# A change to a kernel

A Trainium2 kernel in raw Bass. Each change is traced through the code before it is run; then its result is given, and at the end why.

## The inputs

From the reference program:

~~~python
D_MODEL = 1024
BATCH = 1
SEQ = 2048
DEPTH = 1
DEC_BATCH = 8
DEC_SEQ = 4
PAST_LEN = 16384
PAGE_SIZE = 128
M_HEADS = 4
M_QK_DIM = 64
M_V_DIM = 128
M_WIDTH = M_HEADS * M_V_DIM
M_CHUNK = 128
FORGET_BIAS = 3.0
A_HEADS = 8
A_KV_HEADS = 2
A_GROUP = A_HEADS // A_KV_HEADS
A_HEAD_DIM = 64
A_WIDTH = A_HEADS * A_HEAD_DIM
WINDOW = 128
ROPE_THETA = 10000.0
D_FF = 2816
CONV_W = 3
EPS = 1e-6
SPLIT_SIZES = (M_HEADS * M_QK_DIM, M_HEADS * M_QK_DIM, M_WIDTH, M_WIDTH, M_HEADS, M_HEADS,
               A_WIDTH, A_KV_HEADS * A_HEAD_DIM, A_KV_HEADS * A_HEAD_DIM, 2 * D_MODEL)
D_IN_PROJ = sum(SPLIT_SIZES)
kernel_name = "hybrid_mlstm_swa_convffn_step"
F32 = jnp.float32
_drawn_inputs = setup_inputs
def setup_inputs(seed: int = 0) -> dict:
    key = jax.random.key(seed)
    ks = jax.random.split(key, 24)
    nrm = jax.random.normal
    D = D_MODEL
    return {
        "x_prompt": nrm(ks[0], (BATCH, SEQ, D), F32),
        "x_sample": nrm(ks[1], (DEC_BATCH, DEC_SEQ, D), F32),
        "state_mlstm_C": 0.5 * nrm(ks[2], (DEPTH, DEC_BATCH, M_HEADS, M_QK_DIM, M_V_DIM), F32),
        "state_mlstm_n": 0.5 * nrm(ks[3], (DEPTH, DEC_BATCH, M_HEADS, M_QK_DIM), F32),
        "state_mlstm_m": nrm(ks[4], (DEPTH, DEC_BATCH, M_HEADS), F32),
        "cache_swa_k": nrm(ks[5], (DEPTH, DEC_BATCH, WINDOW, A_KV_HEADS, A_HEAD_DIM), F32),
        "cache_swa_v": nrm(ks[6], (DEPTH, DEC_BATCH, WINDOW, A_KV_HEADS, A_HEAD_DIM), F32),
        "state_ffn_conv": nrm(ks[7], (DEPTH, DEC_BATCH, CONV_W - 1, 2 * D_FF), F32),
        "g_mix": 1.0 + 0.05 * nrm(ks[8], (DEPTH, D), F32),
        "w_in": nrm(ks[9], (DEPTH, D, D_IN_PROJ), F32) * D ** -0.5,
        "b_igate": 0.1 * nrm(ks[10], (DEPTH, M_HEADS), F32),
        "b_fgate": FORGET_BIAS + 0.5 * nrm(ks[11], (DEPTH, M_HEADS), F32),
        "g_mhead": 1.0 + 0.05 * nrm(ks[12], (DEPTH, M_HEADS, M_V_DIM), F32),
        "a_sinks": 0.5 * nrm(ks[13], (DEPTH, A_KV_HEADS, A_GROUP), F32),
        "w_a": nrm(ks[14], (DEPTH, M_WIDTH, D), F32) * M_WIDTH ** -0.5,
        "w_b": nrm(ks[15], (DEPTH, A_WIDTH, D), F32) * A_WIDTH ** -0.5,
        "w_out": nrm(ks[16], (DEPTH, D, D), F32) * D ** -0.5,
        "g_ffn": 1.0 + 0.05 * nrm(ks[17], (DEPTH, D), F32),
        "w_up": nrm(ks[18], (DEPTH, D, 2 * D_FF), F32) * D ** -0.5,
        "w_conv": nrm(ks[19], (DEPTH, CONV_W, 2 * D_FF), F32) * CONV_W ** -0.5,
        "b_conv": 0.02 * nrm(ks[20], (DEPTH, 2 * D_FF), F32),
        "w_down": nrm(ks[21], (DEPTH, D_FF, D), F32) * D_FF ** -0.5,
        "g_final": 1.0 + 0.05 * nrm(ks[22], (D,), F32),
    }
def setup_inputs(seed=0):
    import zlib
    import numpy as np
    out = dict(_drawn_inputs(seed))
    spreads = {}
    factors = {'g_mhead': 3.567, 'a_sinks': 122.508, 'b_conv': 3.761}
    for name, (base, spread) in spreads.items():
        noise = np.random.default_rng([zlib.crc32(name.encode()), seed]).standard_normal(out[name].shape)
        drawn = base * np.exp(spread * noise) if base else spread * noise
        out[name] = __import__('jax').numpy.asarray(drawn.astype(out[name].dtype))
    for name, factor in factors.items():
        out[name] = (out[name] * factor).astype(out[name].dtype)
    return out
~~~

## The kernel

This version passes the check below. Parts that the changes do not touch are left out, as marked.

~~~python
import math
from contextlib import ExitStack
import concourse.bass as bass
from concourse import mybir
F32 = mybir.dt.float32
F32R = mybir.dt.float32r
ALU = mybir.AluOpType
ACT = mybir.ActivationFunctionType
AX = mybir.AxisListType
P = 128
D = 1024
KT = D // P
# ... lines 13 to 23 left out
EPS = 1e-6
# ... lines 25 to 28 left out
def constants():
# ... lines 30 to 36 left out
    parts["ones"] = np.ones((P, P))
# ... lines 38 to 59 left out
ROWS = [(0, C_QK, 512), (512, C_MV, 512), (1024, C_AQ, 512), (1536, C_AK, 264)]
# ... lines 61 to 63 left out
SAMPLE = GROUP_A
# ... lines 65 to 67 left out
def project_phase(nc, a, scratch, ctx, ev, sb, pb, next_ev):
    def wait(engine, name, count):
        if not (isinstance(count, int) and count <= 0):
            engine.wait_ge(ev(name), count)
# ... lines 72 to 74 left out
    low, high = scratch["low"], scratch["high"]
    k8 = lambda t: t.rearrange("p (k c) -> p k c", k=KT)
    ident, ones = high[:, 8720:8848], high[:, 8848:8976]
    gmix = sb("a_gmix", [P, KT])
    half = sb("a_half", [P, 1])
    raw = [k8(low[:, 2112 * i:2112 * i + 2112]) for i in range(WRAWS)]
    wh, wl = sb("a_wh", [P, KT, WROW], F32R), sb("a_wl", [P, KT, WROW], F32R)
    xt = [k8(high[:, 1024 * i:1024 * i + 1024]) for i in range(2)]
    xn = [k8(high[:, 2048 + 1024 * i:3072 + 1024 * i]) for i in range(2)]
    xsq = k8(high[:, 4096:5120])
    xh = [sb(f"a_xh{i}", [P, KT, P], F32R) for i in range(GROUP_A)]
    xl = [sb(f"a_xl{i}", [P, KT, P], F32R) for i in range(GROUP_A)]
    ssum, rdiag = high[:, 8976:9104], high[:, 9104:9232]
    rvar, rtok = sb("a_rvar", [P, 1]), sb("a_rtok", [P, 1])
    assert (CHUNKS % GROUP_A) < 2
    out = [high[:, 5120 + WROW * i:5120 + WROW * i + WROW] for i in range(2)] + [sb("a_out2", [P, WROW])]
    pp = [pb(f"a_pp{i}", [P, 512]) for i in range(4)]
    pst, prb = pb("a_pst", [P, 512]), pb("a_prb", [P, 512])
    xs, blank = sb("a_xs", [P, KT, SAMP]), low[:, 6400:6625]
    sout = [low[:, 6400:6528], low[:, 6528:6656], high[:, 9232:9360], sb("a_sout", [P, 66])[:]]
    samp_ps = pb("a_samp", [P, 512])
    G = GROUP_A
    slot = lambda n: n if n < G else (n - 1) % G
    use = lambda n: 0 if n < G else (n - 1) // G
    prior = lambda n: n - 4 if n < 2 * G + 1 else n - 3
    first = [(n, j) for j in range(G) for n in range(G - 1)] + [(G - 1, j) for j in range(G)] + [(n, j) for j in range(G, NP) for n in range(G)]
    order = [(n, PIECES[j][0], PIECES[j][2], j + 1) for n, j in first] + [(n, c, w, NP) for n in range(G + 1, N) for c, _, w in ROWS]
    place = {u[0:2]: i for i, u in enumerate(order)}
    last_of = lambda n: max(i for i, u in enumerate(order) if u[0] == n) + 1
    later = range(GROUP_A + 2, N)
    end = len(first)
    sum_at = {2: 2, 7: SAMPLE, end - 6: G + 1, **{place[n - 1, ROWS[0][0]]: n for n in later}}
# ... lines 107 to 112 left out
    def _(sp):
# ... lines 114 to 126 left out
        sp.dma_start(ones[:], a["consts"][:, CAT["ones"][0]:CAT["ones"][1]]).then_inc(ev("cst_in"), 16)
# ... lines 128 to 140 left out
        def sample_rows_out():
            sp.wait_ge(ev("samp_read"), len(ROWS))
            for r, (c0, w) in enumerate(samp_rows):
# ... lines 144 to 146 left out
        def ahead():
# ... lines 148 to 150 left out
            sp.dma_start(low[:, 0:KT * TB].rearrange("p (k t) -> p k t", k=KT), xns[:, :, 0:TB]).then_inc(next_ev("gx_in"), 16)
            for u in range(GRAWS):
                at = KT * TB + KT * P * u
                sp.dma_start(k8(low[:, at:at + KT * P]), a["w_mix"][:, :, C_MO + P * u:C_MO + P * u + P]
# ... lines 155 to 193 left out
    def _(pe):
        def norm_sum(n):
# ... lines 196 to 199 left out
            pe.matmul(pst[:, 0:1], ssum[:], ones[:, 0:1], start=True, stop=True).then_inc(ev("st_done"), 1)
        def norm_rows(n):
# ... lines 202 to 205 left out
            pe.matmul(prb[:, 0:P], ones[:], rdiag[:], start=True, stop=True).then_inc(ev("rb_done"), 1)
        def sample_row(r):
# ... lines 208 to 211 left out
            part = lambda j: (2 * r + j // 2, w * (j % 2)) if r < 3 else (2 * r, w * j)
            for j in range(4):
                s = part(j)[0]
                wait(pe, f"w_again{s % WRAWS}", 16 * (s // WRAWS + 1))
            for k in range(KT):
                for j in range(4):
                    s, c = part(j)
# ... lines 219 to 225 left out
        for i, (n, c0, w, pieces) in enumerate(order):
# ... lines 227 to 234 left out
            norm_sum(sum_at.get(i, N))
# ... lines 236 to 239 left out
    def _(act):
# ... lines 241 to 246 left out
        def x_high(n):
# ... lines 248 to 250 left out
            if n == SAMPLE:
                act.activation(xs[:, 0:4, :], xn[n % 2][:, 0:4, 0:SAMP], ACT.Copy).then_inc(ev("x_hi"), 1)
                return
            wait(act, "proj", last_of(prior(n)) if n > G else 0)
            act.activation(xh[slot(n)][:], xn[n % 2][:], ACT.Copy).then_inc(ev("x_hi"), 1)
        def w_high(j):
# ... lines 257 to 260 left out
            act.activation(wh[:, :, c0:c0 + w], raw[j % WRAWS][:, :, 0:w], ACT.Copy).then_inc(ev("w_hi"), 1)
# ... lines 262 to 269 left out
        for i, (n, c0, w, pieces) in enumerate(order):
# ... lines 271 to 281 left out
            act.activation(out[slot(n)][:, c0:c0 + w], pp[i % 4][:, 0:w], ACT.Copy).then_inc(ev("pp_read"), 1)
            if i in samp_at:
# ... lines 284 to 286 left out
                act.activation(sout[r], samp_ps[:, 0:samp_rows[r][1]], ACT.Copy).then_inc(ev("samp_read"), 1)
    @block.vector
    def _(dve):
        def reduce(n):
# ... lines 291 to 293 left out
            wait(dve, "st_done", n)
            dve.tensor_reduce(ssum[:], xsq[:].rearrange("p k t -> p t k"), AX.X, ALU.add).then_inc(ev("ssum_ready"), 1)
        def variance(n):
            if n >= N:
                return
            wait(dve, "st_done", n + 1)
            wait(dve, "rtok_ready", n)
            dve.tensor_scalar(rvar[:], pst[:, 0:1], 1.0 / D, EPS, ALU.mult, ALU.add).then_inc(ev("rvar_ready"), 1)
        def normed(n):
# ... lines 303 to 308 left out
            dve.tensor_tensor(xn[n % 2][:], xt[n % 2][:], prb[:, None, 0:P].to_broadcast([P, KT, P]), ALU.mult
                              ).then_inc(ev("xn_ready"), 1)
        def x_low(n):
# ... lines 312 to 318 left out
            dve.tensor_tensor(xl[slot(n)][:], xn[n % 2][:], xh[slot(n)][:].bitcast(F32), ALU.subtract).then_inc(ev("x_lo"), 1)
        def w_low(j):
# ... lines 321 to 324 left out
            dve.tensor_tensor(wl[:, :, c0:c0 + w], raw[j % WRAWS][:, :, 0:w], wh[:, :, c0:c0 + w].bitcast(F32), ALU.subtract
# ... lines 326 to 357 left out
    def _(pool):
# ... lines 359 to 361 left out
        for n in range(N):
            q = n % 2
            wait(pool, "xsq_ready", n + 1)
            pool.tensor_tensor(xt[q][:], xt[q][:], gmix[:, :, None].to_broadcast([P, KT, P]), ALU.mult
# ... lines 366 to 370 left out
            pool.tensor_tensor(rdiag[:], ident[:], rtok[:].to_broadcast([P, P]), ALU.mult).then_inc(ev("rdiag_ready"), 1)
            if n == 2:
                pool.memset(blank, 0.0).then_inc(ev("blank"), 1)
SPANS = 5
TB = (SEQ + SAMP) // SPANS
MO = 4
SGN = MO + 2 * KT
# ... lines 378 to 394 left out
def mixer_phase(nc, a, scratch, ctx, ev, sb, pb, next_ev):
    def wait(engine, name, count):
        if not (isinstance(count, int) and count <= 0):
            engine.wait_ge(ev(name), count)
    N, S = CHUNKS + 1, 1
# ... lines 400 to 402 left out
    low, high = scratch["low"], scratch["high"]
    at = [0]
    def part(shape):
        w = math.prod(shape)
        at[0] += w
        t = high[:, at[0] - w:at[0]]
# ... lines 409 to 460 left out
    kc = part([SEQS, P])
    vc = part([SEQS, KVH, HD])
    kct = part([SEQS, P])
    cs = part([2, SEQS, DA])
    qbz = part([2, SEQS * (SAMP + STEPS)])
    aqp = sb("aqp", [P, P])
    decs = sb("decs", [P, 2 * SEQS])
    raw = [low[:, KT * TB + KT * P * i:KT * TB + KT * P * i + KT * P] for i in range(GRAWS)]
    wh = [sb(f"gwh{i}", [P, KT * P], F32R) for i in range(GWS)]
    wl = [sb(f"gwl{i}", [P, KT * P], F32R) for i in range(GWS)]
    xs = low[:, 0:KT * TB]
# ... lines 472 to 475 left out
    aqz, ptn = part([SEQS * (P + 16)]), part([512])
    kwm = part([MH, SEQS, DK])
# ... lines 478 to 488 left out
    def bc(ap, shape):
        return ap.to_broadcast(shape)
    block = ctx.enter_context(nc.Block())
    def rows_ready(engine, n):
        engine.wait_ge(ev(f"rows_in{(n - 1) % 2}"), 64 * ((n + 1) // 2))
    def cupped(engine, n):
        if n == S:
            engine.wait_ge(ev("cup_s"), SEQS)
        else:
            wait(engine, "cup", n - 1)
    decays = [am, dx]
    def hh_stored(engine, n, q):
        wait(engine, f"hh_out{q}", 16 * ((n + 1) // 2) if n > 0 else 0)
    @block.sync
    def _(sp):
# ... lines 504 to 530 left out
        def unit_load(u):
# ... lines 532 to 536 left out
            if i < MO:
                sp.dma_start(dst.rearrange("p (k c) -> p k c", k=KT), a["w_mix"][:, :, C_MO + P * i:C_MO + P * i + P]
                             ).then_inc(ev(f"gw_in{u % GRAWS}"), 16)
            else:
                sp.dma_start(dst, a["w_gate"][(i - MO) // 2, (i - MO) % 2]).then_inc(ev(f"gw_in{u % GRAWS}"), 16)
# ... lines 542 to 592 left out
        def ahead():
# ... lines 594 to 601 left out
            sp.dma_start(gated, sgs[0, 0:MO].rearrange("f p t -> p f t")).then_inc(next_ev("sgm_in"), 16)
            sp.dma_start(ghd, a["g_mhead"].rearrange("(k p) -> p k", p=P), allow_slow_non_contiguous=True).then_inc(next_ev("ghd_in"), 16)
            for j in range(2):
                sp.dma_start(heads[:, MO * j:MO * j + MO], hhs[:, MO * j:MO * j + MO, 0:TB]).then_inc(next_ev(f"hh_in{j}"), 16)
# ... lines 606 to 608 left out
            for j in range(2):
                sp.dma_start(gates[j], sgs[0, MO + j]).then_inc(next_ev("sg_first0"), 16)
# ... lines 611 to 643 left out
    def unit_act(act, u):
# ... lines 645 to 648 left out
        act.activation(kept(u), pp[:, u % 2, 0:TB], ACT.Copy).then_inc(ev("g_read"), 1)
    def span_high(act, b, h):
        act.wait_ge(ev("gx_in"), 16 * (b + 1))
        wait(act, "gmm", 2 * SGN * b - 1 + h if b else 0)
        for k in range(KT // 2 * h, KT // 2 * (h + 1)):
            act.activation(xh[:, k, :], xst[:, k, :], ACT.Copy).then_inc(ev("gx_hi"), 1)
    def unit_high(act, u):
# ... lines 656 to 659 left out
        act.activation(wh[u % GWS][:], raw[u % GRAWS], ACT.Copy).then_inc(ev("gw_hi"), 1)
    def unit_low(dve, u):
# ... lines 662 to 664 left out
        dve.tensor_tensor(wl[u % GWS][:], raw[u % GRAWS], wh[u % GWS][:].bitcast(F32), ALU.subtract
                          ).then_inc(ev("gw_lo"), 1)
    def unit_x(dve, u, h):
        if u < GUNITS and u % SGN == 0:
            for k in range(KT // 2 * h, KT // 2 * (h + 1)):
                wait(dve, "gx_hi", KT * (u // SGN) + k + 1)
                dve.tensor_tensor(xl[:, k, :], xst[:, k, :], xh[:, k, :].bitcast(F32), ALU.subtract
# ... lines 672 to 684 left out
    def units_dve(dve, n, k):
        for i, (u, h) in enumerate(PLACES[n][k]):
# ... lines 687 to 724 left out
    def gates_log_dve(dve):
        dve.wait_ge(ev("gl_ready"), 1)
        dve.wait_ge(ev("gm_ready"), 1)
        dve.tensor_tensor(gm[:], gm[:], gn[:], ALU.subtract).then_inc(ev("lf_ready"), 1)
    def gates_sum_dve(dve):
# ... lines 730 to 732 left out
        dve.tensor_tensor(acall[:], gz[:, :, 0:4], b, ALU.subtract).then_inc(ev("acall_ready"), 1)
        dve.wait_ge(ev("ball_ready"), 1)
        dve.wait_ge(ev("acall_ready"), 1)
    def gates_act(act):
# ... lines 737 to 739 left out
        act.activation(gn[:], gn[:], ACT.Ln, bias=1.0).then_inc(ev("gl_ready"), 1)
# ... lines 741 to 827 left out
    def run_dve_all(dve):
# ... lines 829 to 833 left out
        dve.tensor_tensor(exall[:, 0], m0s, cmx[:], ALU.subtract)
        dve.scalar_tensor_tensor(exall[:, 1], ball[:, 0:CHUNKS, :], -1.0, cmx[:], ALU.mult, ALU.subtract)
        dve.tensor_tensor(exall[:, 2], acall[:, 0:CHUNKS, :], mlall[:], ALU.subtract)
        dve.tensor_tensor(exall[:, 3], m0s, mlall[:], ALU.subtract).then_inc(ev("exall_ready"), 1)
# ... lines 838 to 842 left out
    def run_act_all(act):
# ... lines 844 to 847 left out
        act.activation(decall[0:DK], exall[0:DK, 3, :, 0:4:2], ACT.Copy)
        act.activation(decall[DK:P], exall[DK:P, 3, :, 1:4:2], ACT.Copy).then_inc(ev("decall_ready"), 1)
    def run_act_out(act):
        act.wait_ge(ev("nmt_tr"), 1)
        act.activation(run[0][0:W4, 0:P], p3[0:W4, 0:P], ACT.Copy).then_inc(ev("nmt_ready"), 1)
    def mix_pe_a(pe, n, q):
# ... lines 854 to 856 left out
        pe.matmul(p3[:], K("ones"), adiag[:].rearrange("p h s -> p (h s)"), start=True, stop=True
# ... lines 858 to 960 left out
    def mix_dve_max(dve, n, q, mask="mask_s"):
# ... lines 962 to 974 left out
        dve.tensor_tensor(ex[:, 0:4], m0[:], bm[:, 4:8], ALU.subtract)
        dve.scalar_tensor_tensor(ex[:, 4:8], bm[:, 0:4], -1.0, bm[:, 4:8], ALU.mult, ALU.subtract
# ... lines 977 to 991 left out
    def mix_dve_last(dve, n, q):
# ... lines 993 to 995 left out
        dve.tensor_tensor(wx[:, 0:4], acall[:, row_of(n), :], P_LAST[:, 4:8], ALU.subtract)
        dve.tensor_tensor(wx[:, 4:8], m0[:], P_LAST[:, 4:8], ALU.subtract).then_inc(ev("wx_ready"), 1)
# ... lines 998 to 1001 left out
    def mix_dve_sm(dve, n, q, i):
# ... lines 1003 to 1014 left out
        dve.tensor_tensor(pair(sk[i][:]), sinks(i), pair(smx[i][:]), ALU.subtract).then_inc(ev("sk_ready"), 1)
    def mix_dve_pn(dve, n, q, i):
# ... lines 1017 to 1019 left out
        dve.reciprocal(srd[i][:], sden[i][:]).then_inc(ev("srd_ready"), 1)
# ... lines 1021 to 1034 left out
    def mix_dve_h(dve, n, q):
# ... lines 1036 to 1046 left out
        dve.reciprocal(rd[:], dn[:]).then_inc(ev("rd_ready"), 1)
# ... lines 1048 to 1051 left out
    def mix_dve_h2(dve, n, q):
# ... lines 1053 to 1055 left out
        dve.tensor_scalar(hv[:], hv[:], 1.0 / DV, EPS, ALU.mult, ALU.add).then_inc(ev("hv2_ready"), 1)
# ... lines 1057 to 1067 left out
    def mix_act_tr(act, n, q):
        wait(act, "aq_tr", n)
        wait(act, "sc_done", 2 * n - 2)
        act.activation(aqs[:] if n == S else aqt[:], p45[:, 1, :].rearrange("p (a b) -> p a b", a=4), ACT.Copy).then_inc(ev("aqt_ready"), 1)
        wait(act, "k_tr", n)
        act.activation(kts[:] if n == S else ktr[:, q, :], P_KT, ACT.Copy).then_inc(ev("kt_ready"), 1)
        wait(act, "qk_tr", n)
        wait(act, "inter_done", n - 1)
        act.activation(qkt[:], p45[:, 0, :].rearrange("p (a b) -> p a b", a=4), ACT.Copy).then_inc(ev("qkt_ready"), 1)
    def mix_dve_low(dve, n, q):
        wait(dve, "aqt_ready", n)
        wait(dve, "sc_done", 2 * n - 2)
        dve.tensor_tensor(aql[:], p45[:, 1, :].rearrange("p (a b) -> p a b", a=4), aqt[:].bitcast(F32), ALU.subtract
                          ).then_inc(ev("aql_ready"), 1)
        wait(dve, "kt_ready", n)
        dve.tensor_tensor(ktl[:, q, :], P_KT, ktr[:, q, :].bitcast(F32), ALU.subtract).then_inc(ev("ktl_ready"), 1)
    def mix_act_dx(act, n, q):
        wait(act, "ex_ready", n)
        wait(act, "sb_ready", n - 1)
        for h in range(MH):
            ins = act.activation(dx[:, h, :], am[:, h, :], ACT.Exp, bias=nmx[:, h:h + 1])
# ... lines 1089 to 1092 left out
    def mix_act_decay(act, n, q):
        wait(act, "masked", n - S)
        for h in range(MH):
            ins = act.activation(decays[q][:, h, :], decays[q][:, h, :], ACT.Exp, bias=acall[:, row_of(n), h:h + 1])
# ... lines 1097 to 1101 left out
    def mix_act_p(act, n, q, i):
# ... lines 1103 to 1105 left out
        for x in range(AG):
            ins = act.activation(sm[i][:, x, :], sm[i][:, x, :], ACT.Exp, bias=snm[i][:, x:x + 1],
                                 accum_out=sum_[i][:, x:x + 1])
        ins.then_inc(ev("p_ready"), 1)
    def mix_act_pt(act, n, q, i):
        wait(act, "p_tr", 2 * n - 1 + i)
        wait(act, "pv_done", 2 * n - 2 + i)
        act.activation(pt[:], p45[:].rearrange("p a (b c) -> p (a b) c", b=4), ACT.Copy).then_inc(ev("pt_ready"), 1)
    def mix_act_st(act, n, q):
        wait(act, "s_tr", n)
        wait(act, "intra_done", n - 1)
        act.activation(st[:], p3[:].rearrange("p (a b) -> p a b", a=4), ACT.Copy).then_inc(ev("st_ready"), 1)
    def mix_act_hm(act, n, q):
        wait(act, "hm_tr", n)
        hh_stored(act, n - 2, q)
        act.activation(ht[q][:, 0:4, :], p3[:].rearrange("p (a b) -> p a b", a=4), ACT.Copy).then_inc(ev("hmt_ready"), 1)
    def mix_act_ha(act, n, q, i):
        wait(act, "pv_done", 2 * n - 1 + i)
        hh_stored(act, n - 2, q)
        act.activation(blocks(ht[q])[:, :, i, :], P_PV.rearrange("p (g t) -> p g t", g=KVH), ACT.Copy
                       ).then_inc(ev("hat_ready"), 1)
    def mix_pool_v(pool, n, q):
        rows_ready(pool, n)
        wait(pool, "pv_done", 2 * n - 2)
        pool.tensor_tensor(var[:, q], ar[q][:, 640:768].rearrange("p (h d) -> p h d", h=KVH), bc(K("ones")[:, 0:1, None], [P, KVH, HD]), ALU.mult).then_inc(ev("vr_ready"), 1)
# ... lines 1131 to 1153 left out
    def samp_act_kc(act):
        act.wait_ge(ev("kc_tr"), 1)
        act.activation(kct, p45[:].rearrange("p a (b c) -> p (a b) c", b=4), ACT.Copy).then_inc(ev("kct_ready"), 1)
# ... lines 1157 to 1179 left out
    def samp_dve_sm(dve):
# ... lines 1181 to 1192 left out
        dve.tensor_tensor(k[:, 0:KVH], sinkr[:], x[:, 0:KVH], ALU.subtract).then_inc(ev("sk_ready"), 2)
    def samp_act_p(act):
        wait(act, "sk_ready", 2 * S - 1)
        act.activation(ske[0][:, 0:KVH], sk[0][:, 0:KVH], ACT.Exp)
        for g in range(KVH):
            t = sm[0][:].rearrange("p a b -> p (a b)")[:, g * (P + SAMP):(g + 1) * (P + SAMP)]
            ins = act.activation(t, t, ACT.Exp, bias=snm[0][:, g:g + 1], accum_out=sum_[0][:, g:g + 1])
        ins.then_inc(ev("p_ready"), 2)
    def samp_dve_pn(dve):
# ... lines 1202 to 1205 left out
        dve.reciprocal(srd[0][:, 0:KVH], sden[0][:, 0:KVH]).then_inc(ev("srd_ready"), 2)
# ... lines 1207 to 1215 left out
    def samp_act_pt(act):
        wait(act, "p_tr", 2 * S - 1)
        act.activation(ptn[0:SAMP, 256:512], p45[0:SAMP, 0, 256:512], ACT.Copy)
        act.activation(ptn[:, 0:256], p45[:, 0, 0:256], ACT.Copy).then_inc(ev("pt_ready"), 2)
# ... lines 1220 to 1237 left out
    def samp_act_ha(act):
        wait(act, "pv_done", 2 * S)
        hh_stored(act, S - 2, 0)
        for g in range(KVH):
            for i in range(2):
                src = P_PV[:, 64 * g:64 * g + 64].rearrange("p (b i t) -> p b i t", b=SEQS, i=2)[:, :, i, :]
                ins = act.activation(ht[0][:, 4 + 2 * g + i, 0:SAMP].rearrange("p (b t) -> p b t", b=SEQS), src, ACT.Copy)
# ... lines 1245 to 1298 left out
    def gated_dve(dve):
# ... lines 1300 to 1303 left out
        for k in range(MO):
# ... lines 1305 to 1528 left out
PT = SEQ // BLOCKS
BS = SEQS // BLOCKS
T = PT + BS * STEPS
GT, GROUPS = 6, 3
LAST = FT - GT * GROUPS
SPANS = 5
TB = (SEQ + SAMP) // SPANS
END = SPANS - 1
WEND = TB - SAMP
UW = 2 + WEND + SEQS * (2 + STEPS)
PARTS = (LAST,) + (GT,) * GROUPS
BEGIN = [sum(PARTS[:p]) for p in range(len(PARTS) + 1)]
TILE = list(range(GT * GROUPS, FT)) + list(range(GT * GROUPS))
RAWS, WS, PSB, SGS = 3, 3, 6, 3
MO = 4
SGN = MO + 2 * KT
FILL = 2
def halves(b):
    t0, t1 = TB * b, min(TB * b + TB, SEQ)
    out = []
    for h in range(BLOCKS):
        lo, hi = max(t0, h * PT), min(t1, h * PT + PT)
        if lo < hi:
            out.append((h, lo - h * PT, hi - h * PT, lo - t0))
    if b == END:
        out += [(h, PT, T, WEND + h * BS * STEPS) for h in range(BLOCKS)]
    return out
def plan():
    units = [("branch", 0, i) for i in range(KT)] + [("out", 0, i) for i in range(KT)]
    held = []
    for b in range(SPANS):
        more = [("branch", b + 1, i) for i in range(KT)] + [("out", b + 1, i) for i in range(KT)] if b < END else []
# ... lines 1561 to 1564 left out
        for p in range(len(PARTS)):
            stop = BEGIN[p + 1] + (p + 1 < len(PARTS))
# ... lines 1567 to 1569 left out
            mine, more = more[:share], more[share:]
            if p + 1 == len(PARTS):
                units += mine + held
                mine = []
            for o in range(KT):
                if b == END and p + 2 == len(PARTS) and o >= KT // 2:
# ... lines 1576 to 1578 left out
                if mine and (o % 2 == 1 or len(mine) > 7 - o):
                    units.append(mine.pop(0))
            units += mine
    return units
def part_of(r):
    return next(p for p in range(len(PARTS)) if r < BEGIN[p + 1])
PLAN = plan()
AT = {u: v for v, u in enumerate(PLAN)}
# ... lines 1587 to 1591 left out
def tiles_of(kind, i):
    return KT if kind != "down" else PARTS[i // KT]
def norm1_at(b):
    return 0 if b == 0 else 2 * b - 1
def final_at(b):
    return 2 * b + 2 if b < END else 2 * SPANS - 1
def ahead_of_ffn(scratch):
    high, at = scratch["high"], RAWS * KT * P
    tile = lambda x, k: high[:, x:x + k * TB].rearrange("p (k t) -> p k t", k=k)
    return ([high[:, KT * P * i:KT * P * i + KT * P] for i in range(RAWS)], tile(at, MO), tile(at + MO * TB, KT),
            [high[:, AHEAD_G + TB * j:AHEAD_G + TB * j + TB] for j in range(2)], scratch["ghd"][:])
CONV = 4 * (UW + TB)
AHEAD_G = RAWS * KT * P + MO * TB + max(CONV, KT * TB)
HIGH = 9424
def ffn_phase(nc, a, scratch, ctx, ev, sb, pb, next_ev):
    def wait(engine, name, count):
        if not (isinstance(count, int) and count <= 0):
            engine.wait_ge(ev(name), count)
    hhs, sgs = scratch["mixed"], scratch["gates"]
    ones = sb("f_ones", [P, P])
    eps, spare = sb("f_eps", [P, 1]), sb("f_spare", [P, 1])
    gffn, gfin = sb("f_gffn", [P, KT]), sb("f_gfin", [P, KT])
    raw, sgm, heads, gates0, ghd = ahead_of_ffn(scratch)
    low, high = scratch["low"], scratch["high"]
# ... lines 1616 to 1618 left out
    wh = [sb(f"f_wh{i}", [P, KT * P], F32R) for i in range(WS)]
    wl = [sb(f"f_wl{i}", [P, KT * P], F32R) for i in range(WS)]
    xh, xl = sb("f_xh", [P, KT, TB], F32R), sb("f_xl", [P, KT, TB], F32R)
    hh, hl = sb("f_hh", [P, KT, TB], F32R), sb("f_hl", [P, KT, TB], F32R)
    mh, ml = sb("f_mh", [P, KT, TB], F32R), sb("f_ml", [P, KT, TB], F32R)
    gh, gl = sb("f_gh", [P, GT, TB], F32R), sb("f_gl", [P, GT, TB], F32R)
    xres = [low[:, KT * TB * i:KT * TB * (i + 1)].rearrange("p (k t) -> p k t", k=KT) for i in range(2)]
    conv = AHEAD_G - max(CONV, KT * TB)
    u = [[high[:, conv + UW * (2 * i + s):conv + UW * (2 * i + s + 1)] for s in range(2)] for i in range(2)]
    conv += 4 * UW
# ... lines 1629 to 1634 stand in the diff
            return [xres[1][:, 2 * o - 6 + s, :] for s in range(2)]
        return [t[:] for t in sgi[(o % 7 if b == 0 else KT * (b - 1) + o) % SGS]]
    def gate_event(b, o):
        n = KT * (b - 1) + o
        return (f"sg_first{o}", 32) if b == 0 else (f"sg_in{n % SGS}", 32 * (n // SGS + 1))
    head_of = lambda b, k: heads[:, k, :] if b == 0 else hl[:, k, :].bitcast(F32)
    ps = [pb(f"f_ps{i}", [P, 512]) for i in range(PSB)]
    stp = pb("f_st", [P, 512])
    block = ctx.enter_context(nc.Block())
    def samp(t):
        return t[:, 2 + WEND:UW].rearrange("p (s j) -> p s j", s=SEQS)
    def shifted(b, flat, t, j):
        w = WEND if b == END else TB
        out = [(flat[:, 0:w], t[:, j:j + w])]
        if b == END:
            out.append((flat[:, WEND:TB].rearrange("p (s j) -> p s j", s=SEQS), samp(t)[:, :, j:j + STEPS]))
        return out
    def by_half(t, j):
        return t[:, 2 + WEND:UW].rearrange("p (h s j) -> p h s j", h=BLOCKS, s=BS)[:, :, :, j:j + 2]
    def evacuated(engine, q):
        engine.wait_ge(ev(f"ps_read{q % PSB}"), q // PSB + 1)
    last_part = lambda b, p: b == END and p + 1 == len(PARTS)
# ... lines 1657 to 1667 stand in the diff
        def source(kind, b, i):
            if kind == "branch":
                return a["w_br"][i].rearrange("s p c -> p s c")
            if kind == "out":
                return a["w_out"][i]
            if kind == "up":
                return a["w_up"][TILE[i // 2], i % 2]
            return a["w_dl"][i % KT] if i < KT else a["w_dn"][i // KT - 1, i % KT]
        def load(v):
# ... lines 1677 to 1685 left out
        def half_in(b, j):
            sp.dma_start(hl[:, MO * j:MO * j + MO, :].bitcast(F32), hhs[:, MO * j:MO * j + MO, TB * b:TB * b + TB]
# ... lines 1688 to 1691 left out
        def outgates_in(b):
            wait(sp, "h_lo", KT * b)
            sp.dma_start(sgm, sgs[b, 0:MO].rearrange("f p t -> p f t")).then_inc(ev("sgm_in"), 16)
        def gates_in(b, o):
            if b > 0 or o == 7:
                wait(sp, "mixed_lo", max(KT * b + o - SGS + 1, KT) if b else 1)
            for s in range(2):
                sp.dma_start(gate_tiles(b, o)[s], sgs[b, MO + 2 * o + s]).then_inc(ev(gate_event(b, o)[0]), 16)
        def residual(b):
            for h, lo, hi, at in halves(b):
                sp.dma_start(xres[b % 2][:, :, at:at + hi - lo],
                             a["xb"][h].rearrange("k p t -> p k t")[:, :, lo:hi]).then_inc(ev("xr_in"), 16)
        def result(b, k):
            wait(sp, "rinv_used", KT * final_at(b) + k + 1)
            for h, lo, hi, at in halves(b):
                sp.dma_start(a["o_y"][h, k][:, lo:hi], xres[b % 2][:, k, at:at + hi - lo]).then_inc(ev("y_out"), 16)
# ... lines 1708 to 1710 left out
        for v, (kind, b, i) in enumerate(PLAN):
# ... lines 1712 to 1731 left out
                heads_in(n)
                outgates_in(n)
            if kind == "up" and b > 0 and 16 <= i < 24:
                result(b - 1, i - 16)
            if kind == "up" and b < END and i == (26 if b else 10):
                wait(sp, "y_out", stored(b))
                wait(sp, "mixed_lo", KT)
                residual(b + 1)
        sp.wait_ge(ev("tail_ready"), 2 * FT * SPANS)
# ... lines 1741 to 1747 stand in the diff
        sp.wait_ge(ev("oc_out"), 16 * BLOCKS)
        sp.wait_ge(ev("y_out"), stored(END) + 16 * KT // 2)
        sp.wait_ge(ev("ys_out"), 16 * 2 * BLOCKS)
    @block.tensor
    def _(pe):
        def product(v, q, col, K, xhi, xlo, k0, low=None, at=0):
            s, n = v % WS, q % PSB
            if col == 0:
                wait(pe, "w_hi", v + 1)
            for k in range(K):
                if low:
                    wait(pe, low, at + k + 1)
                for x in (xhi, xlo):
                    pe.matmul(ps[n][:, 0:TB], wh[s][:, (col + k) * P:(col + k) * P + P], x[:, k0 + k, :],
                              start=(k == 0 and x is xhi), stop=False)
            if col == 0:
                wait(pe, "w_lo", v + 1)
            for k in range(K):
                mm = pe.matmul(ps[n][:, 0:TB], wl[s][:, (col + k) * P:(col + k) * P + P], xhi[:, k0 + k, :],
                               start=False, stop=(k == K - 1))
            mm.then_inc(ev("mm_done"), 1)
        def column_sum(n):
# ... lines 1770 to 1775 stand in the diff
            pe.matmul(stp[:, 0:TB], ones[:], acc[:], start=True, stop=False)
            wait(pe, "sq_ready", KT * n + KT)
            pe.matmul(stp[:, 0:TB], ones[:], sq[(KT - 1) % 2][:], start=False, stop=True).then_inc(ev("st_done"), 1)
        for v, (kind, b, i) in enumerate(PLAN):
            q = BANK[v]
            wait(pe, f"ps_read{q % PSB}", q // PSB)
            if kind == "branch":
                if i == 0 and b > 0:
                    wait(pe, "h_lo", KT * (b + 1))
                product(v, q, 0, MO, hh, hl, 0, "h_lo" if v == 0 else None)
                wait(pe, f"ps_read{(q + 1) % PSB}", (q + 1) // PSB)
                product(v, q + 1, MO, MO, hh, hl, MO, "h_lo" if v == 0 else None, MO)
                if b == 1 and i == 0:
                    pe.wait_ge(ev("fones_ready"), 1)
                    column_sum(norm1_at(0))
            elif kind == "out":
                if i == 0 and b > 0:
                    wait(pe, "mixed_lo", KT * (b + 1))
                product(v, q, 0, KT, mh, ml, 0, "mixed_lo" if i == b == 0 else None)
            elif kind == "up":
                if i == 0 and b > 0:
# ... lines 1797 to 1810 stand in the diff
        def w_high(v):
            if v >= len(PLAN):
                return
            s, w = v % RAWS, tiles_of(PLAN[v][0], PLAN[v][2]) * P
            wait(act, f"w_in{s}", 16 * (v // RAWS + 1))
            if v >= WS:
                wait(act, "mm_done", DONE[v - WS])
            act.activation(wh[v % WS][:, 0:w], raw[s][:, 0:w], ACT.Copy).then_inc(ev("w_hi"), 1)
        def square(n, o, b):
            wait(act, "acc_ready", KT * n + o - 1)
            act.activation(sq[o % 2][:], xres[b % 2][:, o, :], ACT.Square).then_inc(ev("sq_ready"), 1)
        def root(n):
            act.wait_ge(ev("st_done"), n + 1)
            wait(act, "rinv_used", KT * n)
            act.activation(rinv[:], stp[:, 0:TB], ACT.Sqrt, bias=eps[:], scale=1.0 / D).then_inc(ev("rt_ready"), 1)
        def weighted(k):
# ... lines 1827 to 1832 stand in the diff
        def gates(b, o):
            wait(act, *gate_event(b, o))
            for t in gate_tiles(b, o):
                act.activation(t, t, ACT.Sigmoid).then_inc(ev("sg_ready"), 1)
        def h_high(b, k):
            if k < MO:
                wait(act, "h_gated", MO * b + k + 1)
            else:
                wait(act, "hh_in1", 16 * (b + 1))
            act.activation(hh[:, k, :], sgm[:, k, :] if k < MO else head_of(b, k), ACT.Copy).then_inc(ev("h_hi"), 1)
        def mixed_high(b, o):
            wait(act, "mixed", KT * b + o + 1)
            act.activation(mh[:, o, :], gate_tiles(b, o)[0], ACT.Copy).then_inc(ev("mixed_hi"), 1)
        def x_high(b, k):
            wait(act, "rinv_used", KT * norm1_at(b) + k + 1)
            act.activation(xh[:, k, :], u[k // 2 % 2][k % 2][:, 0:TB], ACT.Copy).then_inc(ev("x_hi"), 1)
        def g_high(b, r):
            wait(act, "hid_ready", FT * b + r + 1)
            p = part_of(r)
            if last_part(b, p):
                act.wait_ge(ev("mm_done"), DONE[AT["out", END, KT - 1]])
            elif (b, p) != (0, 0):
                part_stored(act, *((b, p - 1) if p else (b - 1, len(PARTS) - 1)))
            act.activation(hidden(b, p)[0][:, r - BEGIN[p], :], c[r % 2][0][:], ACT.Copy).then_inc(ev("g_hi"), 1)
        def evacuate(b, r, s, q):
# ... lines 1858 to 1862 left out
            for flat, wide in shifted(b, p, u[r % 2][s], 2):
                ins = act.activation(wide, flat, ACT.Copy)
            ins.then_inc(ev("u_ready"), 1)
            act.activation(c[r % 2][s], p, ACT.Identity, bias=taps[:, f, 4 * s + 3:4 * s + 4],
                           scale=taps[:, f, 4 * s + 2:4 * s + 3]).then_inc(ev(f"ps_read{q % PSB}"), 1)
# ... lines 1868 to 1876 left out
        for v, (kind, b, i) in enumerate(PLAN):
# ... lines 1878 to 1883 left out
            if kind == "out":
# ... lines 1885 to 1887 left out
                square(norm1_at(b), i, b)
                if b == 0:
                    if i == 2:
                        outgates(1)
                    if 3 <= i < 7:
                        for k in (2 * i - 6, 2 * i - 5):
                            h_high(1, (k + MO) % KT)
            elif kind == "branch":
                if b == 1 and i == 0:
                    act.wait_ge(ev("f_par"), 16 * (3 + BLOCKS))
                    act.wait_ge(ev("fones_ready"), 1)
                    act.activation(spare[:], eps[:], ACT.Sqrt)
                    root(norm1_at(0))
                if b == 1 and i < FILL:
                    for k in range(KT * i // FILL, KT * (i + 1) // FILL):
                        x_high(0, k)
            elif kind == "up":
                r, s = i // 2, i % 2
                if b > 0 and i < KT:
                    square(final_at(b - 1), i, b - 1)
                if 0 < b < END and i < KT:
# ... lines 1909 to 1914 stand in the diff
                evacuate(b, r, s, q)
                if s:
                    gelu(b, r)
                elif r:
                    g_high(b, r - 1)
            else:
                p, o = i // KT, i % KT
                if b == END and p + 2 == len(PARTS) and o == KT // 2 + 1:
# ... lines 1923 to 1942 stand in the diff
    @block.vector
    def _(dve):
        def w_low(v):
            if v >= len(PLAN):
                return
            s, n, w = v % RAWS, v % WS, tiles_of(PLAN[v][0], PLAN[v][2]) * P
            wait(dve, "w_hi", v + 1)
            dve.tensor_tensor(wl[n][:, 0:w], raw[s][:, 0:w], wh[n][:, 0:w].bitcast(F32), ALU.subtract
                              ).then_inc(ev("w_lo"), 1)
        def h_gate(b, k):
            wait(dve, "hh_in0", 16 * (b + 1))
            wait(dve, "sgm_ready", b + 1)
            dve.scalar_tensor_tensor(sgm[:, k, :], hl[:, k, :].bitcast(F32), ghd[:, k:k + 1], sgm[:, k, :], ALU.mult, ALU.mult
                                     ).then_inc(ev("h_gated"), 1)
        def h_low(b, k):
# ... lines 1958 to 1963 stand in the diff
                              ).then_inc(ev("mixed_lo"), 1)
        def invert(n):
            dve.wait_ge(ev("rt_ready"), n + 1)
            dve.reciprocal(rinv[:], rinv[:]).then_inc(ev("rinv_ready"), 1)
            dve.wait_ge(ev("rinv_ready"), n + 1)
        def normed(t, src, k, g):
            return dve.scalar_tensor_tensor(t, src[:, k, :], g[:, k:k + 1], rinv[:], ALU.mult, ALU.mult
                                            ).then_inc(ev("rinv_used"), 1)
        def x_normed(b, k):
            wait(dve, "x_lo", KT * b + k - 3)
            normed(u[k // 2 % 2][k % 2][:, 0:TB], xres[b % 2], k, gffn)
        def x_low(b, k):
            wait(dve, "x_hi", KT * b + k + 1)
            dve.tensor_tensor(xl[:, k, :], u[k // 2 % 2][k % 2][:, 0:TB], xh[:, k, :].bitcast(F32), ALU.subtract
# ... lines 1978 to 1985 left out
        def y_normed(b, k):
            normed(xres[b % 2][:, k, :], xres[b % 2], k, gfin)
# ... lines 1988 to 1996 left out
                ins = dve.scalar_tensor_tensor(o, t, tap(0), o, ALU.mult, ALU.add)
            ins.then_inc(ev(f"conv{s}"), 1)
        def g_low(b, r):
            wait(dve, "g_hi", FT * b + r + 1)
            slot, (thigh, tlow) = r - BEGIN[part_of(r)], hidden(b, part_of(r))
            dve.tensor_tensor(tlow[:, slot, :], c[r % 2][0][:], thigh[:, slot, :].bitcast(F32), ALU.subtract
                              ).then_inc(ev("g_lo"), 1)
        h_low(0, 0)
        w_low(0)
# ... lines 2006 to 2012 stand in the diff
        for v, (kind, b, i) in enumerate(PLAN):
            w_low(v + WS - 1)
            q = BANK[v]
            p = ps[q % PSB][:, 0:TB]
            if kind == "branch":
                wait(dve, "sg_ready", 2 * (KT * b + i + 1))
                g0, g1 = gate_tiles(b, i)
                wait(dve, "mm_done", DONE[v] - 1)
                dve.tensor_tensor(g0, g0, p, ALU.mult).then_inc(ev(f"ps_read{q % PSB}"), 1)
# ... lines 2022 to 2026 left out
                if b == 1 and i == 0:
                    dve.wait_ge(ev("f_par"), 16 * (3 + BLOCKS))
                    invert(norm1_at(0))
                    x_split(0, 0, KT)
            elif kind == "out":
# ... lines 2032 to 2038 left out
                wait(dve, "mm_done", DONE[v])
                dve.tensor_tensor(xres[b % 2][:, i, :], p, xres[b % 2][:, i, :], ALU.add).then_inc(ev(f"ps_read{q % PSB}"), 1)
                if b == 0 and 3 <= i < 7:
                    for k in (2 * i - 6, 2 * i - 5):
                        if k < MO:
                            h_gate(1, k)
                        h_low(1, (k + MO) % KT)
            elif kind == "up":
                r, s = i // 2, i % 2
                if 0 < b < END and i < KT:
# ... lines 2049 to 2054 stand in the diff
                    y_normed(b - 1, i - 12)
                evacuated(dve, q)
                taps_of(b, r, s)
                if s == 0 and r:
                    g_low(b, r - 1)
                if PLAN[v - 1][0] == "branch":
                    mixed_low(*PLAN[v - 1][1:])
            else:
                part, o = i // KT, i % KT
                if b == END and part + 2 == len(PARTS) and o == KT // 2 + 1:
                    g_low(b, FT - 1)
                if part + 1 == len(PARTS):
                    if b < END:
                        if o == 2:
                            invert(norm1_at(b + 1))
                        if o in (3, 5):
# ... lines 2071 to 2084 stand in the diff
            unit = ones[:, 0:1] if len(src.shape) == 2 else (ones[:, 0:1, None] if len(src.shape) == 3 else ones[:, 0:1, None, None])
            return pool.tensor_tensor(dst, src, unit.to_broadcast(list(src.shape)), ALU.mult)
        def total(n, o):
            wait(pool, "sq_ready", KT * n + o + 1)
            if o:
                wait(pool, "acc_ready", KT * n + o)
                pool.tensor_tensor(acc[:], acc[:], sq[o % 2][:], ALU.add).then_inc(ev("acc_ready"), 1)
            else:
                wait(pool, "st_done", n)
                copy(acc[:], sq[0][:]).then_inc(ev("acc_ready"), 1)
# ... lines 2095 to 2100 left out
        def head(b, r, s):
# ... lines 2102 to 2107 left out
            if b == END:
                ins = copy(by_half(t, 0), cst[:, :, f, 8 * s:8 * s + 8].rearrange("p h (s j) -> p h s j", s=BS))
            ins.then_inc(ev("head_ready"), 1)
        def tail(b, r, s):
# ... lines 2112 to 2114 left out
            t, w = u[r % 2][s], WEND if b == END else TB
            ins = copy(oc[:, 1, f, 2 * s:2 * s + 2], t[:, w:w + 2])
            if b == END:
# ... lines 2118 to 2127 left out
        for v, (kind, b, i) in enumerate(PLAN):
            if kind == "branch":
                mix(b, i)
            elif kind == "out":
                total(norm1_at(b), i)
            elif kind == "up":
# ... lines 2134 to 2138 left out
                if b > 0 and i < KT:
                    total(final_at(b - 1), i)
                if i % 2:
                    r = i // 2
                    for s in range(2):
                        tail(b, r, s)
                    for s in range(2):
                        if r + 1 < FT:
                            head(b, r + 1, s)
# ... lines 2148 to 2158 stand in the diff
        "rows": nc.dram_tensor("proj_rows", [CHUNKS + 1, P, WROW], F32).ap(),
        "mixed": nc.dram_tensor("mixer_rows", [P, KT, SEQ + SAMP], F32).ap(),
        "maxima": nc.dram_tensor("chunk_maxima", [CHUNKS, MH * P], F32).ap(),
        "gates": nc.dram_tensor("gate_rows", [SPANS, SGN, P, TB], F32).ap(),
    }
    def events_of(tag):
        events = {}
        def ev(name):
            if name not in events:
                events[name] = nc.alloc_semaphore(tag + name)
            return events[name]
# ... lines 2170 to 2175 left out
    with ExitStack() as outer:
        for name, width in (("low", 2 * KT * TB), ("high", HIGH), ("ghd", MO)):
            scratch[name] = outer.enter_context(nc.sbuf_tensor("both_" + name, [P, width], F32))
# ... lines 2179 to 2185 left out
def kernel(**inputs):
# ... lines 2187 to 2193 left out
    xs = g["x_sample"].reshape(SAMP, D)
    x[CHUNKS, :, :, :SAMP] = xs.reshape(SAMP, KT, P).transpose(2, 1, 0)
    xb = np.concatenate([g["x_prompt"][0].reshape(BLOCKS, PT, D), xs.reshape(BLOCKS, BS * STEPS, D)], 1)
# ... lines 2197 to 2206 left out
    w_dn = np.stack([tiled(dn[i * GT * P:(i + 1) * GT * P], GT) for i in range(GROUPS)])
    w_dl = tiled(dn[GROUPS * GT * P:], LAST)
# ... lines 2209 to 2242 left out
    y = r["o_y"].reshape(BLOCKS, D, T).transpose(0, 2, 1)
# ... lines 2244 to 2248 left out
    return (y[:, :PT].reshape(1, SEQ, D), y[:, PT:].reshape(SEQS, STEPS, D),
# ... lines 2250 to 2253 left out
~~~

## The check

Each version is built for the chip and then run in the instruction-level simulator with its race detector on. The run must end, and the outputs must be finite and agree with the reference within bounds. A version can fail by a data race, a semaphore race, a deadlock, NaN or inf, wrong values, a read of memory that it has not written, or a refusal by the build. The simulator fills memory that was never written with NaN and refuses most reads of bytes that still belong to an earlier tile.

## Change 1, to the kernel above

~~~diff
--- before.py
+++ after.py
@@ -1629,6 +1629,8 @@
     c = [[high[:, conv + TB * (2 * i + s):conv + TB * (2 * i + s + 1)] for s in range(2)] for i in range(2)]
     sq = [sb(f"f_sq{i}", [P, TB]) for i in range(2)]
     acc, rinv = sb("f_acc", [P, TB]), sb("f_rinv", [P, TB])
+    ones_r = sb("f_onesr", [P, P], F32R)
+    sum_at = lambda n: (mh[:, 0, :], ml[:, 0, :]) if n % 2 else (gh[:, GT - 1, :], gl[:, GT - 1, :])
     sgi = [gates0] + [[sb(f"f_sgi{s}{i}", [P, TB]) for s in range(2)] for i in range(1, SGS)]
     def gate_tiles(b, o):
         if b == 0 and 3 <= o < 7:
@@ -1657,11 +1659,7 @@
     hidden = lambda b, p: (mh, ml) if last_part(b, p) else (gh, gl)
     def part_stored(engine, b, p):
         engine.wait_ge(ev("mm_done"), DONE[AT["down", b, KT * p + KT - 1]])
-    Y_POOL = (2, 4, 7)
-    def y_done(engine, k):
-        mine = len([i for i in Y_POOL if i < k])
-        engine.wait_ge(ev("y_dve"), k - mine)
-        wait(engine, "y_pool", mine)
+    COLUMNS = (0, TB // 2)
     last_up = lambda b: DONE[AT["up", b, 2 * FT - 1]]
     @block.sync
     def _(sp):
@@ -1741,7 +1739,7 @@
         for h in range(BLOCKS):
             sp.dma_start(a["o_conv"][1 + h].rearrange("f p c -> p f c"), oc[:, h]).then_inc(ev("oc_out"), 16)
         for k in range(0, KT, 2):
-            y_done(sp, k + 2)
+            sp.wait_ge(ev("y_normed"), k // 2 + 1)
             h, lo, hi, at = halves(END)[0]
             sp.dma_start(a["o_y"][h, k:k + 2].rearrange("k p t -> p k t")[:, :, lo:hi], xres[END % 2][:, k:k + 2, at:at + hi - lo]
                          ).then_inc(ev("y_out"), 16)
@@ -1770,6 +1768,12 @@
             wait(pe, "acc_ready", KT * (n + 1))
             wait(pe, "rt_ready", n)
             pe.matmul(stp[:, 0:TB], ones[:], acc[:], start=True, stop=True).then_inc(ev("st_done"), 1)
+        def rounded_sum(n):
+            wait(pe, "rt_ready", n)
+            wait(pe, "acc_hi", n)
+            pe.matmul(stp[:, 0:TB], ones_r[:], sum_at(n)[0], start=True, stop=False)
+            wait(pe, "acc_lo", n)
+            pe.matmul(stp[:, 0:TB], ones_r[:], sum_at(n)[1], start=False, stop=True).then_inc(ev("st_done"), 1)
         def last_column_sum(n):
             wait(pe, "acc_ready", KT * n + KT - 1)
             wait(pe, "rt_ready", n)
@@ -1797,14 +1801,14 @@
                     wait(pe, "x_lo", KT * (b + 1))
                 product(v, q, 0, KT, xh, xl, 0, "x_lo" if i == b == 0 else None)
                 if i == 10 and b > 0:
-                    column_sum(final_at(b - 1))
+                    rounded_sum(final_at(b - 1))
             else:
                 p, o = i // KT, i % KT
                 if o == 0:
                     wait(pe, "g_lo", FT * b + BEGIN[p + 1])
                 product(v, q, 0, PARTS[p], *hidden(b, p), 0)
                 if p + 1 == len(PARTS) and o == 1 and b < END:
-                    column_sum(norm1_at(b + 1))
+                    rounded_sum(norm1_at(b + 1))
         last_column_sum(final_at(END))
     @block.scalar
     def _(act):
@@ -1827,6 +1831,10 @@
             wait(act, "sq_ready", KT * final_at(END) + k + 1)
             t = xres[END % 2][:, k, :]
             act.activation(t, t, ACT.Identity, scale=gfin[:, k:k + 1]).then_inc(ev("y_weighted"), 1)
+        def sum_high(n):
+            wait(act, "acc_ready", KT * (n + 1))
+            wait(act, "rinv_used", KT * n)
+            act.activation(sum_at(n)[0], acc[:], ACT.Copy).then_inc(ev("acc_hi"), 1)
         def outgates(b):
             wait(act, "sgm_in", 16 * (b + 1))
             act.activation(sgm, sgm, ACT.Sigmoid).then_inc(ev("sgm_ready"), 1)
@@ -1909,6 +1917,8 @@
                     if i == 0:
                         outgates(b + 1)
                     h_high(b + 1, (i + MO) % KT)
+                if b > 0 and i == 9:
+                    sum_high(final_at(b - 1))
                 if b > 0 and i == 10:
                     root(final_at(b - 1))
                 wait(act, "mm_done", DONE[v])
@@ -1923,20 +1933,28 @@
                     g_high(b, FT - 1)
                 if p + 1 == len(PARTS):
                     if b < END:
+                        if o == 0:
+                            sum_high(norm1_at(b + 1))
                         if o == 1:
                             root(norm1_at(b + 1))
                         if o in (3, 5):
                             for k in range(2 * o - 6, 2 * o - 2):
                                 x_high(b + 1, k)
                     else:
+                        if o == 0:
+                            act.activation(spare[:], eps[:], ACT.Sqrt)
                         evacuated(act, q)
                         square(final_at(END), o, b)
                         if o + 1 < KT:
                             weighted(o)
-        root(final_at(END))
+        act.wait_ge(ev("st_done"), final_at(END) + 1)
+        wait(act, "rinv_used", KT * final_at(END))
+        for lo in COLUMNS:
+            act.activation(rinv[:, lo:lo + TB // 2], stp[:, lo:lo + TB // 2], ACT.Sqrt, bias=eps[:], scale=1.0 / D
+                           ).then_inc(ev("last_root"), 1)
         weighted(KT - 1)
         for k in range(0, KT, MO):
-            y_done(act, k + MO)
+            act.wait_ge(ev("y_normed"), (k + MO) // 2)
             for h, lo, hi, at in halves(END)[1:]:
                 act.dma_start(a["o_y"][h, k:k + MO].rearrange("k p t -> p k t")[:, :, lo:hi], xres[END % 2][:, k:k + MO, at:at + hi - lo]
                               ).then_inc(ev("ys_out"), 16)
@@ -1958,6 +1976,10 @@
             wait(dve, "h_hi", KT * b + (k + 1 if b == 0 else k + 5 if k < MO else k - 3))
             src = sgm[:, k, :] if k < MO else head_of(b, k)
             dve.tensor_tensor(hl[:, k, :], src, hh[:, k, :].bitcast(F32), ALU.subtract).then_inc(ev("h_lo"), 1)
+        def sum_low(n):
+            wait(dve, "acc_hi", n)
+            high, low = sum_at(n)
+            dve.tensor_tensor(low, acc[:], high.bitcast(F32), ALU.subtract).then_inc(ev("acc_lo"), 1)
         def mixed_low(b, o):
             wait(dve, "mixed_hi", KT * b + o + 1)
             dve.tensor_tensor(ml[:, o, :], gate_tiles(b, o)[0], mh[:, o, :].bitcast(F32), ALU.subtract
@@ -2006,7 +2028,9 @@
         for k in range(1, KT):
             h_low(0, k)
         dve.memset(ones[:], 1.0)
-        dve.memset(eps[:], EPS)
+        dve.memset(eps[:], EPS).then_inc(ev("ones_set"), 1)
+        dve.wait_ge(ev("ones_set"), 1)
+        dve.tensor_copy(ones_r[:], ones[:])
         dve.memset(oc[:], 0.0).then_inc(ev("fones_ready"), 1)
         w_low(1)
         residuals = 0
@@ -2049,6 +2073,8 @@
                     if i < MO:
                         h_gate(b + 1, i)
                     h_low(b + 1, (i + MO) % KT)
+                if b > 0 and i == 9:
+                    sum_low(final_at(b - 1))
                 if b > 0 and i == 11:
                     invert(final_at(b - 1))
                 if b > 0 and 12 <= i < 20:
@@ -2071,14 +2097,18 @@
                             x_split(b + 1, 2 * o - 6, 2 * o - 2)
                 wait(dve, "mm_done", DONE[v])
                 dve.tensor_tensor(xres[b % 2][:, o, :], p, xres[b % 2][:, o, :], ALU.add).then_inc(ev(f"ps_read{q % PSB}"), 1)
+                if part + 1 == len(PARTS) and o == 0 and b < END:
+                    sum_low(norm1_at(b + 1))
                 if PLAN[v - 1][0] == "branch":
                     mixed_low(*PLAN[v - 1][1:])
-        invert(final_at(END))
-        for k in range(KT):
-            if k not in Y_POOL:
-                wait(dve, "y_weighted", k + 1)
-                t = xres[END % 2][:, k, :]
-                dve.tensor_tensor(t, t, rinv[:], ALU.mult).then_inc(ev("y_dve"), 1)
+        for x, lo in enumerate(COLUMNS):
+            dve.wait_ge(ev("last_root"), x + 1)
+            dve.reciprocal(rinv[:, lo:lo + TB // 2], rinv[:, lo:lo + TB // 2]).then_inc(ev("rinv_ready"), 1)
+        dve.wait_ge(ev("rinv_ready"), final_at(END) + len(COLUMNS))
+        for k in range(0, KT, 2):
+            wait(dve, "y_weighted", k + 2)
+            t = xres[END % 2][:, k:k + 2, :]
+            dve.tensor_tensor(t, t, rinv[:, None, :].to_broadcast([P, 2, TB]), ALU.mult).then_inc(ev("y_normed"), 1)
     @block.gpsimd
     def _(pool):
         def copy(dst, src):
@@ -2148,11 +2178,6 @@
                     product(b, r)
             elif b == END and i // KT + 1 == len(PARTS) and i % KT < KT - 1:
                 total(final_at(END), i % KT)
-        pool.wait_ge(ev("rinv_ready"), final_at(END) + 1)
-        for k in Y_POOL:
-            wait(pool, "y_weighted", k + 1)
-            t = xres[END % 2][:, k, :]
-            pool.tensor_tensor(t, t, rinv[:], ALU.mult).then_inc(ev("y_pool"), 1)
 def build(nc, a):
     scratch = {
         "normed": nc.dram_tensor("xn_rows", [P, KT, (CHUNKS + 1) * P], F32).ap(),
~~~

### Trace

**Step 1. The hunks in order.**
- Adds `ones_r` [128,128] F32R. `sum_at(n)` gives slot 0 of `mh`/`ml` for odd n and slot 5 of `gh`/`gl` for even n.
- Removes `Y_POOL` and `y_done`; adds `COLUMNS = (0, 208)`, since TB = 2080/5 = 416.
- SP output waits on `y_normed` at 1..4.
- PE: `rounded_sum` does two F32R matmuls into `stp`, and waits on `acc_hi` and `acc_lo`. It replaces `column_sum` at up i=10 and at last-part down o=1.
- ACT: `sum_high` at up i=9 and last-part down o=0; a Sqrt on `spare`; the last root in two halves on `last_root`; output waits at 2 and 4.
- DVE: `sum_low`; `ones_set` and the copy into `ones_r`; two half reciprocals; four paired products on `y_normed`.
- Pool: the last three products go.

**Step 2. Space and operands.** The new tile adds 512 bytes per partition. Scratch is 6656 + 9424 + 4 = 16084 words, or 64336 bytes. Printed FFN tiles: `ones` 128, weights 6144, the x/h/m pairs 19968, `gh`/`gl` 4992, `sq` 832, `acc`/`rinv` 832, `sgi` 1664, about 20 small words. That is 34580 words, or 138320 bytes. `taps`, `oc` and `cst` are declared in omitted lines; they are taken as 176 + 880 + 704 words, or 7040 bytes. The estimate is 209696, and 210208 with `ones_r`, against about 208 KiB. About 2,600 bytes remain. The matmuls take F32R on both sides, 416 columns, in one bank. The outputs of `sum_high`, `sum_low` and the `ones_r` copy are F32R typed, so each producer rounds. `rinv[:, None, :]` broadcast to [128,2,416] is an ordinary stride-0 view.

**Step 3. Who writes `ones_r` before PE reads it?** DVE does `memset(ones)`, then `memset(eps)` with the increment, waits for it, then copies. The increment sits on the later memset. The Trainium skill's PSUM page calls the VectorE queue strict FIFO, so the eps completion stands behind the ones memset. The copy is followed by `memset(oc)` with `fones_ready`. PE executes `pe.wait_ge(ev("fones_ready"), 1)` at branch (1,0), ahead of the first `rounded_sum(1)` in span 0's last part.

**Step 4. Do the counts of `acc_hi` and `acc_lo` match n?** The norm numbers are 0; then 1 (down, b=0), 2 (up, b=1), 3 (down, b=1), and so on to 8 (up, b=4); then 9. Norms 0 and 9 use the old paths. `sum_high` runs for 1..8 in that order, so the n-th increment belongs to norm n. A wait for 1 at n=1, 4 at n=4 and 8 at n=8 is exact. `rt_ready` n at PE counts roots 0..n-1, as before.

**Step 5. Is `acc` stable while ACT and DVE read it?** ACT waits `acc_ready` at 8(n+1), all eight totals. DVE follows `acc_hi`. The next overwrite is `total(n+1, 0)`, which waits `st_done` at n+1. PE raises that only after its `acc_lo` wait, so both reads precede the overwrite.

**Step 6. Odd n: is slot 0 of `mh`/`ml` free?** Take b=0, n=1. The earlier readers are the out(1,·) products. The plan executes `units += mine + held` and `mine = []` before the last down part, so out(1,7) precedes o=0. The eighth total depends on its square, whose `xres` source DVE wrote after `wait(dve, "mm_done", DONE[v])`. ACT's wait for `acc_ready` 16 therefore lies behind PE's last read of `mh`. DVE itself passed that `mm_done` before writing `ml`.

The next writer is `mixed_high(2,0)` in span 1. ACT has by then passed `root(1)`, which waits `st_done` 2, after both rounded matmuls. `mixed_low` waits `mixed_hi`. For the final span, `g_high(4,16)` writes `mh` slot 0 with only a printed wait on out(4,7), while `rounded_sum(7)` reads it later than that product. ACT's earlier `root(7)` waited `st_done` 8, so the overwrite is ordered; `g_low` follows `g_hi`.

**Step 7. Even n: is slot 5 of `gh`/`gl` free?** PARTS is (4,6,6,6) and BEGIN is 0,4,10,16,22. Part 0 uses slots 0..3. At b=1, i=9, the last holder of slot 5 was r=21 of span 0. `g_high(1,0)` at i=2 already waited for all of down(0, part 3). `g_low(1,0)` brings DVE behind it through `g_hi`. The down units of part 0 fall between i=9 and i=10 and touch slots 0..3 only. The next writer of slot 5 is `g_high(1,9)` at i=20, after ACT's `root(2)` at i=10 waited `st_done` 3. The same holds at b=4, whose part 0 also lives in `gh`.

**Step 8. Can the new waits form a cycle?** At up i=9, ACT waits for Pool's total of i=7, fed by ACT's own square at i=7; some Pool lines ahead of it are left out. `rinv_used` at 8n, n=2b, needs `x_normed(b,·)`, done during the preceding down part. DVE waits `acc_hi` ahead of its i=9 evacuation wait, and ACT raises it before its own i=9 `mm_done` wait. PE waits `acc_lo` only after the i=10 product. At down o=0, n=2b+1, `rinv_used` 8n needs `y_normed` at i=12..19 of that span, or branch (1,0) for b=0. DVE's o=0 unit needs only PE's o=0 product, while PE first blocks after o=1. ACT's root at o=1 comes after its o=0 `sum_high`. No edge points back.

**Step 9. The tail.** Eight norms plus norm 0 give `rinv_ready` 9; the halves bring 11, matching `final_at(END) + 2`. ACT waits `rinv_used` 72 before overwriting `rinv`. The reciprocal of columns 0..207 may run beside ACT's write of 208..415; the bytes are disjoint, and `last_root` 2 gates the second. The missing tenth `rt_ready` has no remaining waiter: `last_column_sum(9)` asks for 9.

DVE waits `y_weighted` 2, 4, 6, 8; `weighted` runs for 0..6 in the loop and for 7 after the roots. `y_normed` reaches 4; SP asks 1..4 and ACT asks 2 and 4, each covering the rows it sends. Every `y_done` caller and the three Pool products are gone together.

**Step 10. Numbers.** High plus residual reconstructs `acc` to nearly fp32, and one is exact in F32R. `start=True` stands only on the first of the two matmuls, so the second adds. The Sqrt on `spare` writes a tile without printed consumers; the ScalarE page says the back end inserts the table loads activations need.

**Step 11. Weighing.** No fault follows from the printed lines. The riskiest new access is the reuse of `mh`/`ml` slot 0 before the last span's hidden values; ACT's `act.wait_ge(ev("st_done"), n + 1)` in `root` closes it. What stays open is small: the net three extra semaphores against an unseen total, and omitted declarations in the space sum. The forecast is a pass.

Verdict before the run: it passes the check (chance of passing: 88 in 100).

### Result

The version passed the check.

## Why change 1 passed

A near version failed with a data race:

~~~text
RaceCondition: Single-core race (core 0)
WRITE(f_gh) without proper synchronization with prior op READ(f_gh) which is PE instruction #8080, but this WRITE is only synchronized with PE instructions through #8051.
Prior Instruction I-16291 :  PE Matmult out=[dt.float32@f_ps3_set:[[512, 128], [1, 416]]] in=[dt.float32r@f_gh_set+2080:[[2496, 128], [1, 416]], dt.float32r@f_wh2_set+640:[[1024, 128], [1, 128]]] start_tensor_calc=False stop_tensor_calc=False tile_size=(128, 128) tile_position=(0, 0) 
[cut]
~~~

From that version to this one:

~~~diff
--- before.py
+++ after.py
@@ -1631,5 +1631,5 @@
     acc, rinv = sb("f_acc", [P, TB]), sb("f_rinv", [P, TB])
     ones_r = sb("f_onesr", [P, P], F32R)
-    ach, acl = gh[:, GT - 1, :], gl[:, GT - 1, :]
+    sum_at = lambda n: (mh[:, 0, :], ml[:, 0, :]) if n % 2 else (gh[:, GT - 1, :], gl[:, GT - 1, :])
     sgi = [gates0] + [[sb(f"f_sgi{s}{i}", [P, TB]) for s in range(2)] for i in range(1, SGS)]
     def gate_tiles(b, o):
@@ -1772,7 +1772,7 @@
             wait(pe, "rt_ready", n)
             wait(pe, "acc_hi", n)
-            pe.matmul(stp[:, 0:TB], ones_r[:], ach, start=True, stop=False)
+            pe.matmul(stp[:, 0:TB], ones_r[:], sum_at(n)[0], start=True, stop=False)
             wait(pe, "acc_lo", n)
-            pe.matmul(stp[:, 0:TB], ones_r[:], acl, start=False, stop=True).then_inc(ev("st_done"), 1)
+            pe.matmul(stp[:, 0:TB], ones_r[:], sum_at(n)[1], start=False, stop=True).then_inc(ev("st_done"), 1)
         def last_column_sum(n):
             wait(pe, "acc_ready", KT * n + KT - 1)
@@ -1835,5 +1835,5 @@
             wait(act, "acc_ready", KT * (n + 1))
             wait(act, "rinv_used", KT * n)
-            act.activation(ach, acc[:], ACT.Copy).then_inc(ev("acc_hi"), 1)
+            act.activation(sum_at(n)[0], acc[:], ACT.Copy).then_inc(ev("acc_hi"), 1)
         def outgates(b):
             wait(act, "sgm_in", 16 * (b + 1))
@@ -1979,5 +1979,6 @@
         def sum_low(n):
             wait(dve, "acc_hi", n)
-            dve.tensor_tensor(acl, acc[:], ach.bitcast(F32), ALU.subtract).then_inc(ev("acc_lo"), 1)
+            high, low = sum_at(n)
+            dve.tensor_tensor(low, acc[:], high.bitcast(F32), ALU.subtract).then_inc(ev("acc_lo"), 1)
         def mixed_low(b, o):
             wait(dve, "mixed_hi", KT * b + o + 1)
~~~

The risky place is where the rounded column sum is stored. An odd n is summed during the last down part, when `hidden(b, p)` for b < END is `gh, gl` and its six tiles fill slots 0 to 5. The near version put both parities in `gh[:, GT - 1, :]`. Its message names an unordered WRITE(f_gh) against PE's read at `f_gh_set+2080`; 2080 = 5 × 416 is slot 5, and the weight offset 640 = 5 × 128 is the sixth tile. The message does not name the writer, but of the lines that differ only `act.activation(ach, acc[:], ACT.Copy)` writes `gh`, and only its odd n moved; at o = 0 its waits `acc_ready` and `rinv_used` do not cover those down products.

`sum_at = lambda n: (mh[:, 0, :], ml[:, 0, :]) if n % 2 else ...` moves odd n away. `units += mine + held` puts the out products before that part, and the sum needs all eight of their squares, so PE has finished with `mh` and `ml`. Later writers follow `st_done` through `root`. Even n keeps slot 5: it is stored at i = 9 and read by PE after the i = 10 product; the down products in between are part 0's, which use slots 0 to 3, and `part_stored` in `g_high` has covered the previous span's reads. The rule, that a write must be ordered after earlier reads of its bytes, comes from the message; the liveness comes from the code.

On a chip. No chip run of this version is shown, and a pass in the simulator leaves that open.

The trace in hindsight. The forecast was right. Steps 6 and 7 decided it: mh/ml slot 0 is idle for odd n, and gh/gl slot 5 for even n. Recounted: slot 5 is r = 21 in the last part and r = 9 in part 1; `rinv_ready` ends at 11, `rinv_used` at 72. Step 6 rests on left-out lines for the link from DVE's residual add to ACT's square and for how `held` is filled; step 2 guesses the sizes of `taps`, `oc` and `cst`; step 8 leaves some Pool lines open. The result settles that the space and the three net semaphores fit. Step 6 did not spell out that `gh` slot 5 would be live for odd n.

To carry over. When a temporary borrows a slot of a live operand buffer and is used at several places in a schedule, check at each place which products still read that slot and whether a wait before the write covers the last of them.
